# A change to a kernel

A Trainium2 kernel in raw Bass. Each change is traced through the code before it is run; then its result is given, and at the end why.

## The inputs

From the reference program:

~~~python
D_MODEL = 1024
BATCH = 1
SEQ = 256
DEPTH = 2
N_EVEN = (DEPTH + 1) // 2
N_ODD = DEPTH // 2
NORM_EPS = 1e-6
SSD_HEAD_DIM = 64
SSD_HEADS = 16
SSD_GROUPS = 2
SSD_HEADS_PER_GROUP = SSD_HEADS // SSD_GROUPS
SSD_STATE = 128
SSD_CHUNK = 128
CONV_WIDTH = 4
D_SSM = SSD_HEADS * SSD_HEAD_DIM
CONV_DIM = D_SSM + 2 * SSD_GROUPS * SSD_STATE
GLA_HEADS = 4
GLA_KEY_DIM = D_MODEL // 2
GLA_VAL_DIM = D_MODEL
GLA_HEAD_K = GLA_KEY_DIM // GLA_HEADS
GLA_HEAD_V = GLA_VAL_DIM // GLA_HEADS
GLA_GATE_RANK = 16
GLA_GATE_NORM = 16.0
GLA_CHUNK = 64
IN_SIZES = (D_SSM, CONV_DIM, SSD_HEADS, GLA_KEY_DIM, GLA_KEY_DIM, GLA_VAL_DIM, GLA_VAL_DIM, GLA_GATE_RANK)
IN_COLS = sum(IN_SIZES)
MIX_WIDTH = D_SSM + GLA_VAL_DIM
MLA_HEADS = 16
MLA_NOPE = 64
MLA_ROPE = 32
MLA_V = 64
MLA_Q_RANK = 384
MLA_KV_RANK = 256
ROPE_THETA = 10000.0
ATTN_BLOCK = 128
FFN_HIDDEN = -(-(8 * D_MODEL) // (3 * 256)) * 256
N_RET_HEADS = 4
RET_HEAD_DIM = 128
RET_WIDTH = N_RET_HEADS * RET_HEAD_DIM
def setup_inputs(seed=0):
    out = dict(first_inputs(seed))
    for name, value in second_inputs(seed + 1).items():
        if name != "x":
            out[name + "_2"] = value
    return out
def setup_inputs(seed=0):
    import zlib
    import numpy as np
    out = dict(_drawn_inputs(seed))
    spreads = {}
    factors = {'ssd_norm': 3.811,
     'gla_gk_b': 2.731,
     'gla_norm': 6.016,
     'mix_norm_odd': 8.0,
     'q_lora_norm': 8.0,
     'kv_lora_norm': 8.0,
     'q_nope_norm': 8.0,
     'q_rope_norm': 8.0,
     'k_nope_norm': 8.0,
     'k_rope_norm': 8.0,
     'ffn_norm': 2.72,
     'ret_norm_g_2': 31.237,
     'pool_scale_2': 22.693,
     'conv_b_pw1_2': 31.591,
     'conv_b_dw_2': 46.308,
     'conv_ln_g_2': 108.736,
     'conv_ln_b_2': 200.0,
     'conv_b_pw2_2': 200.0,
     'mixer_norm_g_2': 2.877,
     'ffn_norm_g_2': 8.0}
    for name, (base, spread) in spreads.items():
        noise = np.random.default_rng([zlib.crc32(name.encode()), seed]).standard_normal(out[name].shape)
        drawn = base * np.exp(spread * noise) if base else spread * noise
        out[name] = jnp.asarray(drawn.astype(out[name].dtype))
    for name, factor in factors.items():
        out[name] = (out[name] * factor).astype(out[name].dtype)
    return out
~~~

## The kernel

This version passes the check below. Parts that the changes do not touch are left out, as marked.

~~~python
from contextlib import ExitStack
import numpy as np
import concourse.bass as bass
from concourse import mybir
F32 = mybir.dt.float32
F32R = mybir.dt.float32r
I32 = mybir.dt.int32
U32 = mybir.dt.uint32
ALU = mybir.AluOpType
ACT = mybir.ActivationFunctionType
AX = mybir.AxisListType.X
P = 128
EPS = 1e-6
NR = 3
NH = 3
CH = 2048
# ... lines 17 to 26 left out
NCOL = _at
C0 = {"ident": (0, 128), "U": (128, 128), "gmask": (256, 128), "reset": (384, 256), "ones": (640, 128),
# ... lines 29 to 34 left out
def weight_plan():
    plan = [("w_in_s", 0, 8, 0, 32)]
    def stationary(w, c0, n):
        return [(w, 0, 8, c0 + 256 * j, 256) for j in range(n // 256)]
    def moving(w, c0, n):
        return [(w, 4 * k, 4, c0 + 512 * j, 512) for j in range(n // 512) for k in range(2)]
    def rows(w, n):
# ... lines 42 to 54 left out
    plan += rows("w_out", 8)[4:] + rows("w_out", 8)[:4] + ffn("0")
# ... lines 56 to 58 left out
    plan += rows("w_o", 4) + ffn("1")
    plan += moving("ret_w_in", 0, 2560) + rows("mix_w_out", 4)[2:] + rows("mix_w_out", 4)[:2] + ffn("2")
    plan += stationary("pw1", 0, 2048)
    plan += rows("pw2", 4) + ffn("3")
# ... lines 63 to 72 left out
STAGES = ("ssd", "ffn0", "mla", "ffn1", "ret", "ffn2", "conf", "ffn3", "end")
EARLY = {CHUNK["w_uq", 0]: CHUNK["up0", 3], CHUNK["w_uq", 1]: CHUNK["up0", 5], CHUNK["w_uq", 2]: CHUNK["up0", 7],
         CHUNK["w_ukv", 0]: CHUNK["up0", 9]}
RING = [n for n in range(len(PLAN)) if n not in EARLY]
PLACE = {n: i for i, n in enumerate(RING)}
ORDER = []
for _n in RING:
# ... lines 80 to 86 stand in the diff
        self.value = {}
        self.again()
    def again(self):
        self.count = {}
        self.latest = {}
    def sig(self, key, *names, by=1):
        n = self.count.get(key, 0) + by
        self.count[key] = n
        for name in names:
            self.value[name] = (self.sems[key], n)
        self.latest[key.split(".")[0]] = (self.sems[key], n)
        return self.sems[key], by
    def at(self, name):
        return self.value.get(name, (None, 0))
# ... lines 101 to 129 left out
        self.arena, self.at = arena, 0
# ... lines 131 to 135 left out
def cut(ap, a, b=None):
    if b is None:
        return ap.rearrange("p (a b) -> p a b", a=a)
    return ap.rearrange("p (a b c) -> p a b c", a=a, b=b)
def bc(ap, shape, axis):
    return ap.unsqueeze(axis).to_broadcast(shape)
def f32(ap):
    return ap.bitcast(F32)
class SsdTiles:
    def __init__(self, arena):
        room = Room(arena)
        self.xbc = room(12 * 259, 12)
        self.xs = room(2048, 2)
        self.bt = room(256, 2)
        self.zs, self.gs, self.v = room(2048, 2), room(2048, 2), room(2048, 2)
        self.q, self.k, self.X, self.U = (room(1024) for _ in range(4))
        self.kend = room(1024, 2)
        self.S = room(1536, 2, 3)
# ... lines 154 to 159 stand in the diff
        small = room(32 * 14)
        self.w2 = room(512)
        a = 12 * 259 + 2304 + 2048
        self.acc = cut(arena[:, a:a + 3072], 12)
        self.xdt = cut(arena[:, 0:2048], 2)
        (self.dtr, self.nabs, self.u, self.w1, self.lw, self.dm, self.e0, self.dt, self.a, self.ea, self.acol,
         self.eac, self.dec) = [small[:, 32 * i:32 * i + 32] for i in range(13)]
class FfnTiles:
    def __init__(self, arena):
# ... lines 169 to 171 left out
        self.dg, self.rb = arena[:, 3072:3328], arena[:, 3328:3584]
        self.rb2 = bc(self.rb, [P, 2, 256], 1)
class MlaTiles:
    def __init__(self, arena):
        room = Room(arena)
        self.c1 = room(NC1)
# ... lines 178 to 190 left out
        self.maskadd = self.c1[:, 0:256]
        self.cos, self.sin = cut(self.c1[:, 256:288], 2), cut(self.c1[:, 288:320], 2)
        self.cosq, self.sinq = room(64, 2), room(64, 2)
        self.swap = self.o[:, 0, :].rearrange("p (t h e) -> p t h e", t=2, h=16)
class RetTiles:
    def __init__(self, arena):
        room = Room(arena)
        self.c2 = room(NC2)
# ... lines 199 to 204 left out
        self.pw = room(512)
# ... lines 206 to 212 left out
    def cst(self, name):
        a, n = C2[name]
        return self.c2[:, a:a + n]
# ... lines 216 to 222 left out
class ConfTiles:
    def __init__(self, arena):
        room = Room(arena)
        self.rows = room(1024)
# ... lines 227 to 234 left out
        self.dg = cut(self.prod[:, 0, :], 2)
        self.diag = room(2048 * len(DIAG_LOADS), 16 * len(DIAG_LOADS))
# ... lines 237 to 242 left out
def build(nc, d_x, d_ws, d_cols, d_c0, d_c1, d_c2, d_gkw2, d_poolw, d_rows, d_pos, d_diag, d_out):
    ctx = ExitStack()
    with ctx:
        def sb(name, shape, dt=F32):
            return ctx.enter_context(nc.sbuf_tensor(name, shape, dt))
        raw = sb("raw", [P, NR, CH])
        whi = sb("whi", [P, NH, CH], F32R)
        wlo = sb("wlo", [P, NH, CH], F32R)
        both = sb("both", [P, SLOTS, 512], F32R)
        ahi, alo = both[:, :, 0:256], both[:, :, 256:512]
        xt = sb("xt", [P, 2, 1024])
        cols = sb("cols", [P, NCOL])
        c0 = sb("c0", [P, NC0])
        st = sb("st", [P, 256])
# ... lines 257 to 266 left out
        keys += ["act.hi", "dve.lo"] + [f"sp.raw{i}" for i in range(NR)] + [f"sp.{n}" for n in LOADS] + ["sp.out"]
        tally = Tally({k: ctx.enter_context(nc.semaphore("s_" + k.replace(".", "_"))) for k in keys})
        sig, at, last = tally.sig, tally.at, tally.last
        spots = {}
        ssd, ffn, mla, ret, conf = (T(arena) for T in (SsdTiles, FfnTiles, MlaTiles, RetTiles, ConfTiles))
        final_g = arena[:, 6144:7168]
        final_x = cut(arena[:, 4096:6144], 2)
        ones = c0[:, C0["ones"][0]:C0["ones"][0] + 128]
        ident = c0[:, 0:128]
        UM = c0[:, C0["U"][0]:C0["U"][0] + 128]
        gmask = c0[:, C0["gmask"][0]:C0["gmask"][0] + 128].bitcast(U32)
        reset = c0[:, C0["reset"][0]:C0["reset"][0] + 256]
        mhalf = st[:, 128:129]
        eps = c0[:, C0["eps"][0]:C0["eps"][0] + 1]
        sc = 96.0 ** -0.5
        mx, sums = st[:, 32:64], st[:, 64:96]
        def col(name, i=0, n=1, parts=P):
            a = COLS[name][0] + i
            return cols[0:parts, a:a + n]
# ... lines 286 to 293 left out
        def raw_part(n):
            return raw[:, LOAD[n] % NR, 0:width(n)]
        def split_parts(n):
            if n in EARLY:
                return early[n]
            i = PLACE[n] % NH
            return whi[:, i, 0:width(n)], wlo[:, i, 0:width(n)]
        def sp_load(e, name, dst, src):
            e.dma_start(dst, src).then_inc(*sig(f"sp.{name}", f"in.{name}", by=16))
        def sp_program(e):
# ... lines 304 to 313 stand in the diff
                if n == CHUNK["w_o", 0]:
                    e.wait_ge(*at("x2.11"))
                    sp_load(e, "c1", mla.c1[:, :], d_c1)
                if n == CHUNK["ret_w_in", 0] + 4:
                    e.wait_ge(*at("x4.11"))
                    sp_load(e, "c2", ret.c2[:, :], d_c2)
                    sp_load(e, "pw", ret.pw, d_poolw)
                    sp_load(e, "pos", ret.pi, d_pos)
                for i in range(len(DIAG_LOADS)):
                    if n == CHUNK["gate2", 3 + i]:
                        if i == 0:
                            e.wait_ge(*at("x5.11"))
                        sp_load(e, DIAG_LOADS[i], conf.diag[:, 16 * i:16 * i + 16, :], d_diag[i].rearrange("p (a b) -> p a b", a=16))
                if n == CHUNK["pw1", 0] + 4:
                    e.wait_ge(*at("x6.11"))
                    sp_load(e, "rows", conf.rows, d_rows[:, 0:1024])
                if n == CHUNK["gate3", 6] + 4:
                    e.wait_ge(*at("x7.11"))
                    sp_load(e, "fg", final_g, d_rows[:, 1024:2048])
                e.wait_ge(*at(f"lo{ORDER[p - NR]}"))
                if n == 4:
                    e.wait_ge(*at("lo1.b"))
                e.dma_start(raw[:, p % NR, 0:width(n)], d_ws[n, :, 0:width(n)]).then_inc(
                    *sig(f"sp.raw{p % NR}", f"raw{n}", by=16))
            for t in range(2):
                e.wait_ge(*at(f"end.{t}"))
                e.dma_start(d_out[0, t * P:(t + 1) * P, :], final_x[:, t, :]).then_inc(
                    *sig("sp.out", f"out.{t}", by=16))
            e.wait_ge(*at("out.1"))
        def pe_program(e):
            ring = Ring(spots)
            def claim(name, b=None, keep=False):
                b, gone = ring.take(name, b, keep)
                if gone:
                    e.wait_ge(*at(gone))
                return banks[b]
# ... lines 350 to 357 left out
            def tr(out, a):
                k = a.shape[0]
                return e.transpose(out, a, ident[0:k, 0:k])
            def stationary(key, n, b, done, first=None, mid=None):
                wh, wl = weights(n)
                for i in range(2):
                    if mid and i == 1:
                        mid()
                    for k in range(8):
                        if n == 1 and i == 0 and k == 4:
                            e.wait_ge(*at("lo1.b"))
# ... lines 369 to 386 left out
            def moving(key, n, bs, ncols, k0, done=None, first=None, mid=None, at_k=2):
                wh, wl = weights(n)
                kk = PLAN[n][2]
                for k in range(kk):
# ... lines 391 to 394 left out
                    for t in range(2):
                        m = mm3(bs[t][:, 0:ncols], ahi[:, k0 + k, 128 * t:128 * t + 128],
# ... lines 397 to 401 left out
            def rows_out(key, s, n, bs, slots, ready, first, final, mid=None):
                wh, wl = weights(n)
                for i, (t, c) in enumerate(((0, 0), (1, 0), (0, 1), (1, 1)) if mid else ((0, 0), (0, 1), (1, 0), (1, 1))):
                    if mid and i == 3:
                        mid()
                    for k, slot in enumerate(slots):
                        if i == 0:
                            e.wait_ge(*at(ready[k]))
                        m = mm3(bs[2 * t + c][:, :], ahi[:, slot, 128 * t:128 * t + 128],
# ... lines 411 to 415 left out
            def turn_half(key, s, c):
                for t in range(2):
                    e.wait_ge(*at(xname(s, t, c)))
                for j in range(4 * c, 4 * c + 4):
                    if j % 2 == 0:
                        b = claim(f"xT{s}.{j // 2}", (j // 2) if s % 2 or not c else j // 2 + 2)
                    for t in range(2):
                        o = 256 * (j % 2) + 128 * t
                        m = tr(b[:, o:o + 128], xt[:, t, 128 * j:128 * j + 128])
                    if j % 2:
                        m.then_inc(*sig(key, f"xT{s}.{j // 2}"))
            def opened(key, n, names, done, s):
                wh, wl = weights(n)
                for k0 in (0, 4):
                    for i in range(2):
# ... lines 431 to 433 left out
                        for k in range(k0, k0 + 4):
                            fs = slice(128 * i, 128 * i + 128)
                            if i == 0:
                                e.wait_ge(*at(f"xlo{s}.{k}"))
                            e.matmul(b[:, :], wh[:, k, fs], both[:, k, :], start=k == 0, stop=k == 7,
                                     skip_group_check=True)
                            m = e.matmul(b[:, 256:512], wl[:, k, fs], ahi[:, k, :], start=False, stop=k == 7,
# ... lines 441 to 456 stand in the diff
                    if ready:
                        e.wait_ge(*at(ready))
                    m2 = min(2, count - j)
                    for i in range(m2):
                        for t in range(2):
                            m = tr(b[:, 256 * i + 128 * t:256 * i + 128 * t + 128], srcs(t, j + i))
                    m.then_inc(*sig(key, f"{name}.{j // 2}"))
            def ssd_stage():
                key, T = "pe.ssd", ssd
# ... lines 466 to 473 stand in the diff
                    for k in range(8):
                        m = mm3(b[0:32, 0:256], wh[:, k, :], wl[:, k, :], ahi[:, k, :], alo[:, k, :], k == 0, k == 7)
                    m.then_inc(*sig(key, "small", "done0"))
                def turn_xs(t, c):
                    b = claim(f"xs{t}{c}")
                    e.wait_ge(*at("conv2"))
                    for i in range(4):
                        m = tr(b[:, 128 * i:128 * i + 128], T.xbc[:, 4 * c + i, 3 + 128 * t:131 + 128 * t])
# ... lines 482 to 496 left out
                def outputs(n):
# ... lines 498 to 502 left out
                    for i in range(4):
                        h = 8 * g + 4 * hh + i
                        m = e.matmul(yb[:, 64 * (4 * hh + i):64 * (4 * hh + i) + 64],
                                     T.M[:, n % 3, 128 * i:128 * i + 128], T.xdt[:, c, 64 * h:64 * h + 64],
# ... lines 507 to 522 left out
                def kend_turn():
                    for t in range(2):
                        b = claim(f"ke{t}")
                        e.wait_ge(*at("ke"))
                        for h in range(4):
                            m = tr(b[:, 128 * h:128 * h + 128], T.U[:, 256 * h + 128 * t:256 * h + 128 * t + 128])
# ... lines 529 to 537 left out
                def states(h):
# ... lines 539 to 543 left out
                    for c in (0, 2, 1):
                        rows = slice(64 * (c % 2), 64 * (c % 2) + 64)
                        m = e.matmul(bb[c % 2][:, 256 * (c // 2):256 * (c // 2) + 256],
                                     T.kend[rows, c // 2, 128 * h:128 * h + 128], T.v[rows, c // 2, vs], start=True,
                                     stop=True)
                    m.then_inc(*sig(key, f"st{h}"))
                def head(h, spot=None):
# ... lines 551 to 554 left out
                    for t in range(2):
                        e.matmul(b[:, 256 * t:256 * t + 256], T.sT[:, 512 * t + 128 * h:512 * t + 128 * h + 128],
                                 T.v[:, t, vs], start=True, stop=True, skip_group_check=True)
                        for c in (2 * t, 2 * t + 1):
                            if c:
                                r0 = 64 * (c % 2)
                                m = e.matmul(b[r0:r0 + 64, 256 * t:256 * t + 256],
# ... lines 562 to 564 left out
                for j in range(6):
                    stationary(key, 1 + j, claim(f"cv{j}"), f"cv{j}", None if j else 0, None if j else small)
                    if j == 0:
                        b = claim("glT")
                        e.wait_ge(*at("gl"))
                        for t in range(2):
                            m = tr(b[:, 32 * t:32 * t + 32], T.glT[0:32, 128 * t:128 * t + 128])
                        m.then_inc(*sig(key, "glT"))
                    if j == 2:
                        gb = [claim("gk0"), claim("gk1")]
                        e.wait_ge(*at("in.w2"))
                        for h in range(4):
                            m = e.matmul(gb[h // 2][:, 256 * (h % 2):256 * (h % 2) + 256],
                                         T.w2[0:16, 128 * h:128 * h + 128], T.glT[0:16, :], start=True, stop=True)
                        m.then_inc(*sig(key, "gk"))
                    if j == 4:
                        b = claim("acol")
                        e.wait_ge(*at("a"))
                        e.wait_ge(*at("in.c0"))
# ... lines 584 to 596 left out
                for c in range(2):
                    bs = [claim(f"v{c}.{t}") for t in range(2)]
# ... lines 599 to 602 left out
                def turn(j):
                    kt = 2 * j if j < 4 else 2 * (j - 4)
                    src = T.gs if j < 4 else T.zs
                    turn_slots(key, f"ot{j}", lambda t, i: src[:, t, 128 * (kt + i):128 * (kt + i) + 128], 2,
                               f"yg{j}" if j < 4 else ("ys" if j == 4 else None), j if j < 2 else None)
                for c in range(4):
                    bs = [claim(f"gz{c}.{t}") for t in range(2)]
# ... lines 610 to 638 left out
                bs = open_out(0)
# ... lines 640 to 646 left out
            def ffn_stage(f):
                s, key = 2 * f + 1, f"pe.ffn{f}"
                def rstd_rows():
                    b = claim(f"f{f}.rb", 4)
                    e.wait_ge(*at(f"f{f}.dg"))
                    e.matmul(b[:, 0:256], ones, ffn.dg, start=True, stop=True).then_inc(*sig(key, f"f{f}.rbm"))
                following = (lambda: turn_half(("pe.mla", "pe.ret")[f], s + 1, 0)) if f < 2 else None
                for j in range(12):
# ... lines 655 to 661 left out
                    if j == 1:
                        bs = open_out(s)
# ... lines 664 to 668 left out
            def mla_stage():
# ... lines 670 to 672 left out
                bs = [claim(f"dq0.{t}", 2 + t) for t in range(2)]
                moving(key, n0, bs, 512, 0, None, 2, lambda: turn_half(key, 2, 1))
                moving(key, n0 + 1, bs, 512, 4, "dqm0", 2)
                bs = [claim(f"dq1.{t}") for t in range(2)]
# ... lines 677 to 756 left out
                bs = open_out(2)
# ... lines 758 to 765 left out
            def ret_stage():
# ... lines 767 to 808 left out
                for i in range(5):
                    bs = [claim(f"rp{i}.{t}", None if i else 2 + t) for t in range(2)]
# ... lines 811 to 832 left out
                for i in range(4):
                    b = claim(f"pw{i}")
                    e.wait_ge(*at(f"yT{i}"))
                    if i == 0:
                        e.wait_ge(*at("in.pw"))
                    e.matmul(b[:, 0:256], T.pw[:, 128 * i:128 * i + 128], T.yT[:, i, :], start=True,
                             stop=True).then_inc(*sig(key, f"pwm{i}"))
                bs = open_out(4)
# ... lines 841 to 849 left out
            def conf_stage():
# ... lines 851 to 894 left out
                def turned(t):
                    for c in range(4):
                        b = claim(f"xT6.{t}{c}", ((0, 1, 2, 3), (6, 7, 0, 1))[t][c])
                        e.wait_ge(*at(f"dg6.{t}"))
                        for j in range(2):
                            m = e.matmul(b[:, 128 * j:128 * j + 128], xt[:, t, 256 * c + 128 * j:256 * c + 128 * j + 128],
                                         T.dg[:, t, :], start=True, stop=True)
                        m.then_inc(*sig(key, f"xT6.{t}{c}"))
                def first_chunk(n):
                    wh, wl = weights(n)
                    bs = [claim(f"p1.0.{i}", 4 + i) for i in range(2)]
                    for t in range(2):
                        s = slice(128 * t, 128 * t + 128)
                        for k in range(8):
# ... lines 909 to 911 left out
                            for i in range(2):
                                fs = slice(128 * i, 128 * i + 128)
                                e.matmul(cut(bs[i], 2)[:, :, s], wh[:, k, fs], cut(both[:, k, :], 2)[:, :, s], start=k == 0,
                                         stop=k == 7, skip_group_check=True)
                                m = e.matmul(bs[i][:, 256 + 128 * t:384 + 128 * t], wl[:, k, fs], ahi[:, k, s], start=False,
# ... lines 917 to 954 left out
        def act_program(e):
            def hi(n):
                if n >= len(PLAN):
                    return
                e.wait_ge(*at(f"raw{n}"))
                if n not in EARLY and PLACE[n] >= NH:
                    e.wait_ge(*at(f"done{RING[PLACE[n] - NH]}"))
                e.activation(split_parts(n)[0], raw_part(n), ACT.Copy).then_inc(*sig("act.hi", f"hi{n}"))
            def run(key, name, out, a, func, **kw):
                e.activation(out, a, func, **kw).then_inc(*sig(key, *([name] if name else [])))
            def own():
                e.wait_ge(*last("act"))
            def squares(key, s, t, c, spot):
                e.wait_ge(*at(xname(s, t, c)))
                i = 2 * t + c
                run(key, f"sq{s}.{t}{c}", banks[spot][:, :], xt[:, t, half(c)], ACT.Square, accum_out=st[:, i:i + 1])
                if s:
                    tally.value[f"out{s - 1}.{t}{c}.gone"] = at(f"sq{s}.{t}{c}")
            def fill_x(key, s, gname, g0, part=range(4)):
                for i in part:
                    e.wait_ge(*at(f"xT{s}.{i}"))
                    for j in range(2):
                        k = 2 * i + j
                        run(key, f"xhi{s}.{k}", ahi[:, k, :], bank(f"xT{s}.{i}")[:, 256 * j:256 * j + 256], ACT.Copy,
                            scale=col(gname, g0 + k))
            def opening(key, s, gname, g0, n):
# ... lines 981 to 983 left out
                hi(n)
# ... lines 985 to 987 left out
            def fill(key, turned, slots, names, gains, free=None):
                e.wait_ge(*at(turned))
                if free is not None:
                    e.wait_ge(*at(f"done{free}"))
                for j, slot in enumerate(slots):
                    kw = {} if gains[j] is None else {"scale": gains[j]}
                    run(key, names[j], ahi[:, slot, :], bank(turned)[:, 256 * j:256 * j + 256], ACT.Copy, **kw)
            def ssd_stage():
                key, T = "act.ssd", ssd
# ... lines 997 to 1008 stand in the diff
                    run(key, f"e{n}", T.M[:, n % 3, :], T.M[:, n % 3, :], ACT.Exp)
                def pv_copy(g):
                    e.wait_ge(*at(f"pvm{g}"))
                    run(key, f"pv{g}", T.pv[:, g, :], bank(f"pv{g}")[:, :], ACT.Copy)
                    tally.value[f"pv{g}.gone"] = at(f"pv{g}")
                def head_squares(h):
                    e.wait_ge(*at(f"o{h}"))
                    for t in range(2):
# ... lines 1017 to 1019 left out
                        run(key, f"osq{h}", T.X[:, 0:256], bank(f"o{h}")[:, 256 * t:256 * t + 256], ACT.Square,
                            accum_out=st[:, i:i + 1])
                for j in range(6):
                    hi(3 + j)
# ... lines 1024 to 1027 left out
                    run(key, None, T.xbc[:, 2 * j:2 * j + 2, 3:259], cut(b[:, :], 2), ACT.Copy)
                    for i in range(2):
                        ft = 2 * j + i
                        run(key, f"acc{ft}", T.acc[:, ft, :], b[:, 256 * i:256 * i + 256], ACT.Identity,
                            scale=col("conv_w", 36 + ft), bias=col("conv_b", ft))
# ... lines 1033 to 1054 left out
                for i, dst in enumerate((T.k, T.k, T.q, T.q)):
                    hi(9 + i)
                    e.wait_ge(*at(f"kq{i}"))
                    run(key, f"kq{i}.gone", dst[:, half(i % 2)], bank(f"kq{i}")[:, :], ACT.Copy)
# ... lines 1059 to 1063 left out
                    else:
                        for c in range(2):
                            e.wait_ge(*at(f"xsT{i - 2}{c}"))
                            run(key, f"xs{i - 2}{c}.gone", T.xs[:, i - 2, half(c)], bank(f"xs{i - 2}{c}")[:, :],
                                ACT.Copy)
                    if i == 3:
                        e.wait_ge(*at("btT"))
                        run(key, "bt", T.bt[:, :, :], cut(bank("bt")[:, 0:256], 2), ACT.Copy)
                        tally.value["bt.gone"] = at("bt")
                for c in range(2):
                    hi(13 + 2 * c)
                    if c == 0:
                        e.wait_ge(*at("cum"))
                        run(key, "g1", T.U, T.X, ACT.Exp, scale=1.0 / 16)
                    else:
                        exps(1)
                        e.wait_ge(*at("Uend"))
                        run(key, "g3", T.U, T.U, ACT.Exp, scale=1.0 / 16)
                        run(key, "g2", T.X, T.X, ACT.Exp, scale=-1.0 / 16)
                    hi(14 + 2 * c)
                    e.wait_ge(*at(f"vm{c}"))
                    for t in range(2):
                        run(key, f"v{c}.{t}.gone", T.v[:, t, half(c)], bank(f"v{c}.{t}")[:, :], ACT.Copy)
# ... lines 1087 to 1095 left out
                for c in range(4):
                    hi(17 + 2 * c)
                    if c < 3:
                        exps(2 * c + 3)
                    if c == 0:
                        for t in range(2):
                            e.wait_ge(*at(f"keT{t}"))
                            run(key, f"kend{t}", T.kend[:, t, :], bank(f"ke{t}")[:, :], ACT.Copy)
# ... lines 1104 to 1109 left out
                    hi(18 + 2 * c)
# ... lines 1111 to 1174 left out
            def mla_stage():
# ... lines 1176 to 1182 left out
                for t in range(2):
                    e.wait_ge(*at(f"r2.{t}"))
                    run(key, f"dq0.{t}.gone", T.cq[:, t, 0:512], bank(f"dq0.{t}")[:, :], ACT.Copy,
                        scale=st[:, 4 + t:5 + t])
# ... lines 1187 to 1192 left out
                for t in range(2):
                    run(key, f"dq1.{t}.gone", T.cq[:, t, 512:672], bank(f"dq1.{t}")[:, 0:160], ACT.Copy,
                        scale=st[:, 4 + t:5 + t])
# ... lines 1196 to 1223 left out
                def turn_heads(hp):
                    e.wait_ge(*at(f"qT{hp}"))
                    run(key, f"qh{hp}", T.qT[0:96, 2 * hp:2 * hp + 2, :], cut(bank(f"qt{hp}")[0:96, :], 2), ACT.Copy,
                        scale=col("qfull", 0, 1, 96))
# ... lines 1228 to 1323 left out
            def conf_stage():
                key, T = "act.conf", conf
                def rounded(t, a, b):
                    for k in range(a, b):
                        e.wait_ge(*at(f"xT6.{t}{k // 2}"))
                        run(key, f"xhi6.{k}.{t}", ahi[:, k, 128 * t:128 * t + 128],
                            bank(f"xT6.{t}{k // 2}")[:, 128 * (k % 2):128 * (k % 2) + 128], ACT.Copy,
                            scale=col("mixer_norm_g", 8 + k))
# ... lines 1332 to 1336 left out
                def products(ft, a, b):
                    for i in range(a, min(b, ON_POOL[ft])):
                        w = 1 + ON_DVE[ft] + i
                        if i == 0:
                            if ft >= 3:
                                e.wait_ge(*at(f"part.gone{ft - 3}"))
                            run(key, f"part{ft}", T.part[:, ft % 3, :], T.up[:, ft, w:w + 256], ACT.Copy,
                                scale=col("w_dw", 8 * w + ft))
# ... lines 1345 to 1347 left out
                        run(key, f"prod{made[0]}", T.prod[:, made[0] % NX, :], T.up[:, ft, w:w + 256], ACT.Copy,
                            scale=col("w_dw", 8 * w + ft))
# ... lines 1350 to 1360 left out
                def first_tap(ft):
                    e.wait_ge(*at(f"up{ft}"))
                    e.wait_ge(*at(f"acc{ft - 3}.gone" if ft >= 3 else "sq6.11"))
                    run(key, f"tap0.{ft}", bank(f"acc{ft}")[:, 0:256], T.up[:, ft, 0:256], ACT.Identity,
                        scale=col("w_dw", ft), bias=col("b_dw", ft))
                for p in range(8):
                    if p:
                        gate(p - 1)
                    hi(CHUNK["pw1", p] + 2)
# ... lines 1370 to 1378 left out
                hi(CHUNK["pw2", 2])
                def turn(t):
                    s = slice(128 * t, 128 * t + 128)
                    for ft in range(8):
                        e.wait_ge(*at(f"ctm{t}{ft // 4}"))
                        run(key, f"cz{ft}.{t}", T.cv[:, ft, s], bank(f"ct{t}{ft // 4}")[:, 128 * (ft % 4):128 * (ft % 4) + 128],
                            ACT.Silu, scale=col("ln_g", ft), bias=col("ln_b", ft))
                        if ft:
                            e.wait_ge(*at(f"cz{ft - 1}.{t}"))
                            run(key, f"chi{ft - 1}.{t}", ahi[:, ft - 1, s], T.cv[:, ft - 1, s], ACT.Copy)
# ... lines 1389 to 1391 left out
                    run(key, f"chi7.{t}", ahi[:, 7, s], T.cv[:, 7, s], ACT.Copy)
                turn(0)
                turn(1)
                hi(CHUNK["pw2", 3])
                hi(CHUNK["pw2", 3] + 1)
# ... lines 1397 to 1405 left out
        def dve_program(e):
            def own():
                e.wait_ge(*last("dve"))
            def lo(n, a=0, b=None):
# ... lines 1410 to 1412 left out
                e.wait_ge(*at(f"hi{n}"))
                h, l = split_parts(n)
                e.tensor_tensor(l[:, a:b], raw_part(n)[:, a:b], f32(h[:, a:b]), ALU.subtract).then_inc(
                    *sig("dve.lo", f"lo{n}"))
            def tt(key, names, out, a, b, op):
                e.tensor_tensor(out, a, b, op).then_inc(*sig(key, *names))
            def ts(key, names, out, a, s1, op0, s2=None, op1=None):
                if op1 is None:
                    e.tensor_scalar(out, a, s1, None, op0).then_inc(*sig(key, *names))
                else:
                    e.tensor_scalar(out, a, s1, s2, op0, op1).then_inc(*sig(key, *names))
            def stt(key, names, out, a, s, b, op0, op1):
                e.scalar_tensor_tensor(out=out, in0=a, scalar=s, in1=b, op0=op0, op1=op1).then_inc(*sig(key, *names))
            def copy(key, names, out, a):
                e.tensor_copy(out, a).then_inc(*sig(key, *names))
            def recip(key, names, a):
                e.reciprocal(a, a).then_inc(*sig(key, *names))
            def sum_squares(key, s, t):
                e.wait_ge(*at(f"sq{s}.{t}1"))
                tt(key, [f"ss{s}.{t}"], st[:, 4 + t:5 + t], st[:, 2 * t:2 * t + 1], st[:, 2 * t + 1:2 * t + 2], ALU.add)
            def fill_x(key, s, gname, g0, part=range(8)):
                for k in part:
                    i, j = k // 2, k % 2
                    e.wait_ge(*at(f"xhi{s}.{2 * i + 1}"))
                    stt(key, [f"xlo{s}.{k}"] + ([f"xT{s}.{i}.gone"] if j else []), alo[:, k, :],
                        bank(f"xT{s}.{i}")[:, 256 * j:256 * j + 256], col(gname, g0 + k), f32(ahi[:, k, :]), ALU.mult,
                        ALU.subtract)
            def fill(key, turned, slots, his, los, gains):
                for j, slot in enumerate(slots):
                    names = [los[j]] + ([turned + ".gone"] if j == len(slots) - 1 else [])
                    src = bank(turned)[:, 256 * j:256 * j + 256]
                    e.wait_ge(*at(his[-1]))
                    if gains[j] is None:
                        tt(key, names, alo[:, slot, :], src, f32(ahi[:, slot, :]), ALU.subtract)
                    else:
                        stt(key, names, alo[:, slot, :], src, gains[j], f32(ahi[:, slot, :]), ALU.mult, ALU.subtract)
            def residual(key, s, t, part=range(2)):
                for c in part:
                    e.wait_ge(*at(f"sum{s}.{t}{c}"))
                    v = xt[:, t, half(c)]
# ... lines 1453 to 1460 left out
                fill_x(key, s, gname, g0, range(4, 8))
                for t in range(2):
                    sum_squares(key, s, t)
                if s % 2:
                    lo(n, 1024, 2048)
            def ssd_stage():
                key, T = "dve.ssd", ssd
# ... lines 1468 to 1478 stand in the diff
                e.wait_ge(*at("in.cols"))
                fill_x(key, 0, "mix_norm_even", 0)
                lo(2)
                e.wait_ge(*at("in.c0"))
                e.wait_ge(*at("small"))
                copy(key, ["gl", "small.gone"], T.glT[0:32, :], bank("small")[0:32, 0:256])
                def conv(j):
# ... lines 1486 to 1490 left out
                def decays(n):
# ... lines 1492 to 1496 left out
                    for i in range(4):
                        h = 16 * c + 8 * g + 4 * hh + i
                        ts(key, [f"d{n}", f"dec{n}.gone"], T.M[:, n % 3, 128 * i:128 * i + 128],
                           bank(f"dec{n}")[:, 128 * i:128 * i + 128], T.acol[:, h:h + 1], ALU.subtract, 0.0, ALU.min)
                def masked(n):
                    c, g, hh = SSD_UNITS[n]
                    m = T.M[:, n % 3, :]
# ... lines 1504 to 1529 left out
                def states(h):
                    s_ = T.S[:, h % 2]
                    e.wait_ge(*at(f"st{h}"))
# ... lines 1533 to 1535 left out
                    copy(key, [], s_[:, 0, :], bank(f"stA{h}")[:, 0:256])
# ... lines 1537 to 1542 left out
                def head(h):
# ... lines 1544 to 1546 left out
                    for t in range(2):
                        i = 12 + 2 * h + t
                        stt(key, [f"yg{h}", f"o{h}.gone"], T.gs[:, t, vs], bank(f"o{h}")[:, 256 * t:256 * t + 256],
                            st[:, i:i + 1], T.gs[:, t, vs], ALU.mult, ALU.mult)
                for j in range(6):
# ... lines 1552 to 1560 left out
                    if j == 1:
                        e.wait_ge(*at("u"))
                        ts(key, ["w1"], T.w1, T.u, 1.0, ALU.add)
                        own()
                        ts(key, [], T.dm, T.w1, 1.0, ALU.subtract)
                        own()
                        ts(key, [], T.e0, T.dm, 0.0, ALU.is_equal)
# ... lines 1568 to 1745 left out
            def mla_stage():
# ... lines 1747 to 1749 left out
                e.wait_ge(*at("in.c1"))
# ... lines 1751 to 1850 left out
            def ret_stage():
# ... lines 1852 to 1873 left out
                def rotate(src, rot, t, name):
                    s4, r4 = cut(src[:, t, :], 4), cut(rot[:, t, :], 4)
                    x1, x2 = s4[:, :, 0:64], s4[:, :, 64:128]
# ... lines 1877 to 1888 left out
                for i in range(5):
                    n = CHUNK["ret_w_in", 2 * i]
                    lo(n + 2)
                    if i == 0:
                        e.wait_ge(*at("in.pos"))
                        e.wait_ge(*at("in.c2"))
# ... lines 1895 to 1962 left out
            def conf_stage():
# ... lines 1964 to 2018 left out
                def normal(t, c):
                    e.wait_ge(*at(f"cr{t}"))
                    ts(key, [f"ln{t}{c}.gone", f"dn{t}{c}"], T.dn[:, t, half(c)], bank(f"ln{t}{c}")[:, :],
                       T.mv[:, 2 * t:2 * t + 1], ALU.subtract, T.mv[:, 2 * t + 1:2 * t + 2], ALU.mult)
                def losses(t, fts):
                    for ft in fts:
                        s = slice(128 * t, 128 * t + 128)
                        e.wait_ge(*at(f"chi{ft}.{t}"))
                        tt(key, [f"clo{ft}.{t}"], alo[:, ft, s], T.cv[:, ft, s], f32(ahi[:, ft, s]), ALU.subtract)
# ... lines 2028 to 2066 left out
                e.wait_ge(*at("in.rows"))
                for t in range(2):
                    tt(key, [], xt[:, t, :], xt[:, t, :], T.rows, ALU.add)
# ... lines 2070 to 2081 left out
            e.wait_ge(*at("in.fg"))
            for t in range(2):
                e.wait_ge(*at(f"r8.{t}"))
                stt("dve.end", [f"end.{t}"], final_x[:, t, :], xt[:, t, :], st[:, 4 + t:5 + t], final_g, ALU.mult, ALU.mult)
        def pool_program(e):
            e.memset(mhalf, -0.5).then_inc(*sig("pool.ssd"))
            def own():
                e.wait_ge(*last("pool"))
            def tt(key, names, out, a, b, op):
                e.tensor_tensor(out, a, b, op).then_inc(*sig(key, *names))
# ... lines 2092 to 2097 left out
            def rstd_x(key, s):
                for t in range(2):
                    e.wait_ge(*at(f"ss{s}.{t}"))
                    rstd(key, f"r{s}.{t}", st[:, 4 + t:5 + t], 1024)
            def rope(key, x1, x2, tab, ra, rb, name):
                cg1, sg2, cg2, sg1 = tab
                tt(key, [], ra, x2, sg2, ALU.mult)
                tt(key, [], rb, x1, sg1, ALU.mult)
                own()
                tt(key, [], x1, x1, cg1, ALU.mult)
                tt(key, [], x2, x2, cg2, ALU.mult)
                own()
                tt(key, [], x1, x1, ra, ALU.subtract)
                tt(key, [name], x2, x2, rb, ALU.add)
# ... lines 2112 to 2121 stand in the diff
                    e.wait_ge(*at(f"osq{h}"))
                    rstd(key, f"rh{h}", st[:, 12 + 2 * h:14 + 2 * h], 256)
                e.wait_ge(*at("zsq"))
                rstd(key, "rz", st[:, 8:12], 512)
            def mla_stage():
                key, T = "pool.mla", mla
                rstd_x(key, 2)
                e.wait_ge(*at("qsq"))
                rstd(key, "mla.rq", st[:, 8:10], 384)
                e.wait_ge(*at("ksq"))
                rstd(key, "mla.rkv", st[:, 10:12], 256)
                rstd(key, "mla.rk", st[:, 12:14], 32)
# ... lines 2134 to 2151 left out
            def rstd_both(f):
                s = 2 * f + 1
                e.wait_ge(*at(f"ss{s}.1"))
                rstd(f"pool.ffn{f}", f"r{s}", st[:, 4:6], 1024)
# ... lines 2156 to 2203 left out
def shape_constants():
    i = np.arange(P)
    c0 = np.zeros((P, NC0), np.float32)
    c0[:, 0:128] = np.eye(P)
    c0[:, 128:256] = i[:, None] <= i[None, :]
    c0[:, 256:384] = (i[:, None] <= i[None, :]) & (i[:, None] // 64 == i[None, :] // 64)
    c0[:, 384:640] = (np.arange(256) % 64 != 0)[None, :]
    c0[:, 640:768] = 1.0
    c0[:, 768] = EPS
    c1 = np.zeros((P, NC1), np.float32)
    c1[:, 128:256] = np.where(i[None, :] <= i[:, None], 0.0, -1e30)
    inv = (1.0 / (np.float32(10000.0) ** (np.arange(0, 32, 2, dtype=np.float32) / np.float32(32)))).astype(np.float32)
    ang = (np.arange(256, dtype=np.float32)[:, None] * inv[None, :]).astype(np.float32).astype(np.float64)
    c1[:, 256:288] = np.cos(ang).reshape(2, P, 16).transpose(1, 0, 2).reshape(P, 32)
    c1[:, 288:320] = np.sin(ang).reshape(2, P, 16).transpose(1, 0, 2).reshape(P, 32)
    c2 = np.zeros((P, NC2), np.float32)
    lg = np.log1p(-(2.0 ** (-5.0 - np.arange(4))))
    rel = i[None, :] - i[:, None]
    for h in range(4):
        c2[:, 128 * h:128 * h + 128] = np.where(rel >= 0, np.exp(lg[h] * np.maximum(rel, 0)), 0.0) * 128.0 ** -0.5
        c2[:, 512 + h] = np.exp(lg[h] * (127.0 - i)) * 128.0 ** -0.5
        c2[:, 516 + h] = np.exp(lg[h] * (i + 1.0))
# ... lines 2226 to 2234 left out
def pack_inputs(a):
# ... lines 2236 to 2246 left out
    for i in range(4):
        src = ("w_gate", "w_up", "w_down") if i < 2 else ("ffn_w_gate_2", "ffn_w_up_2", "ffn_w_down_2")
# ... lines 2249 to 2251 left out
    for n, (name, k0, kn, c0, cn) in enumerate(PLAN):
        part = w[name][128 * k0:128 * (k0 + kn), c0:c0 + cn].reshape(kn, P, cn)
        ws[n, :, 0:kn * cn] = part.transpose(1, 0, 2).reshape(P, kn * cn)
    cols = np.zeros((P, NCOL), np.float32)
# ... lines 2256 to 2278 left out
    for name, key in (("qfull", "q_nope_norm"), ("kfull", "k_nope_norm")):
# ... lines 2280 to 2284 left out
    rows = np.zeros((P, 2048), np.float32)
# ... lines 2286 to 2294 left out
    c0, c1, c2 = shape_constants()
# ... lines 2296 to 2314 left out
~~~

## The check

Each version is built for the chip and then run in the instruction-level simulator with its race detector on. The run must end, and the outputs must be finite and agree with the reference within bounds. A version can fail by a data race, a semaphore race, a deadlock, NaN or inf, wrong values, a read of memory that it has not written, or a refusal by the build. The simulator fills memory that was never written with NaN and refuses most reads of bytes that still belong to an earlier tile.

## Change 1, to the kernel above

~~~diff
--- before.py
+++ after.py
@@ -80,7 +80,7 @@
     ORDER += [_n] + [m for m, behind in EARLY.items() if behind == _n]
 LOAD = {n: i for i, n in enumerate(ORDER)}
 DIAG_LOADS = tuple(f"diag{i}" for i in range(5))
-LOADS = DIAG_LOADS + ("x0", "x1", "ident", "c0", "cols", "w2", "c1", "c2", "pw", "pos", "rows", "fg")
+LOADS = DIAG_LOADS + ("x0", "x1", "ident", "half1", "c0", "cols", "w2", "c1", "c2", "pw", "pos", "rows", "fg")
 class Tally:
     def __init__(self, sems):
         self.sems = sems
@@ -154,6 +154,7 @@
         self.sT = room(1024)
         self.xdte = room(1024)
         self.M = room(1536, 3)
+        self.dg = cut(self.M[:, 1, 0:256], 2)
         self.pv = room(1024, 2)
         self.cb4 = room(128)
         self.glT = room(256)
@@ -304,10 +305,11 @@
             for t in range(2):
                 sp_load(e, f"x{t}", xt[:, t, :], d_x[0, t * P:(t + 1) * P, :])
             sp_load(e, "ident", ident, d_c0[:, 0:128])
-            for n in (1, 0, 2):
+            sp_load(e, "half1", raw[:, 1, 0:1024], d_ws[1, :, 0:1024])
+            e.dma_start(raw[:, 1, 1024:2048], d_ws[1, :, 1024:2048]).then_inc(*sig("sp.raw1", "raw1", by=16))
+            sp_load(e, "cols", cols[:, :], d_cols)
+            for n in (0, 2):
                 e.dma_start(raw[:, n, 0:width(n)], d_ws[n, :, 0:width(n)]).then_inc(*sig(f"sp.raw{n}", f"raw{n}", by=16))
-                if n == 1:
-                    sp_load(e, "cols", cols[:, :], d_cols)
             sp_load(e, "c0", c0[:, 128:NC0], d_c0[:, 128:NC0])
             sp_load(e, "w2", ssd.w2[0:16, :], d_gkw2)
             for p, n in enumerate(ORDER[3:], 3):
@@ -441,16 +443,6 @@
                                          skip_group_check=True)
                         if k0:
                             m.then_inc(*sig(key, f"{done}.{i}", *([f"done{n}"] if i else [])))
-            def turn_x(key, s, src, ready):
-                bs = [claim(f"xT{s}.{i}") for i in range(4)]
-                for t in range(2):
-                    for c in range(2):
-                        e.wait_ge(*at(ready(t, c)))
-                        for j in range(4 * c, 4 * c + 4):
-                            o = 256 * (j % 2) + 128 * t
-                            m = tr(bs[j // 2][:, o:o + 128], src[:, t, 128 * j:128 * j + 128])
-                            if t == 1 and j % 2:
-                                m.then_inc(*sig(key, f"xT{s}.{j // 2}"))
             def turn_slots(key, name, srcs, count, ready, spot=None):
                 for j in range(0, count, 2):
                     b = claim(f"{name}.{j // 2}", spot)
@@ -466,8 +458,14 @@
                 e.wait_ge(*at("zeros"))
                 for _ in range(9):
                     e.matmul(banks[7][:, 0:256], T.M[:, 0, 0:128], T.M[:, 0, 0:256], start=True, stop=True)
-                e.wait_ge(*at("in.ident"))
-                turn_x(key, 0, T.zs, lambda t, c: f"ssd.xn{t}{c}")
+                bs = [claim(f"xT0.{i}") for i in range(4)]
+                for t in range(2):
+                    e.wait_ge(*at(f"dg0.{t}"))
+                    for k in range(8):
+                        o = 256 * (k % 2) + 128 * t
+                        m = e.matmul(bs[k // 2][:, o:o + 128], xt[:, t, 128 * k:128 * k + 128], T.dg[:, t, :], start=True, stop=True)
+                        if t and k % 2:
+                            m.then_inc(*sig(key, f"xT0.{k // 2}"))
                 def small():
                     b = claim("small")
                     wh, wl = weights(0)
@@ -997,12 +995,11 @@
                 for t in range(2):
                     for c in range(2):
                         squares(key, 0, t, c, 2 * t + c)
-                for t in range(2):
-                    e.wait_ge(*at(f"r0.{t}"))
-                    run(key, f"ssd.xn{t}0", T.zs[:, t, 0:512], xt[:, t, 0:512], ACT.Copy, scale=st[:, 4 + t:5 + t])
-                hi(0)
+                e.wait_ge(*at("raw1"))
+                e.activation(whi[:, 1, 1024:2048], raw[:, 1, 1024:2048], ACT.Copy).then_inc(*sig("act.hi", "hi1.b"))
                 e.wait_ge(*at("in.cols"))
                 fill_x(key, 0, "mix_norm_even", 0)
+                hi(0)
                 hi(2)
                 def exps(n):
                     e.wait_ge(*at(f"d{n}"))
@@ -1468,11 +1465,12 @@
                 e.memset(T.M[:, 0, 0:256], 0.0).then_inc(*sig(key, "zeros"))
                 for t in range(2):
                     sum_squares(key, 0, t)
+                e.wait_ge(*at("in.ident"))
                 for t in range(2):
                     e.wait_ge(*at(f"r0.{t}"))
-                    ts(key, [f"ssd.xn{t}1"], T.zs[:, t, 512:1024], xt[:, t, 512:1024], st[:, 4 + t:5 + t], ALU.mult)
-                e.wait_ge(*at("raw1"))
-                copy(key, ["hi1"], whi[:, 1, :], raw[:, 1, :])
+                    ts(key, [f"dg0.{t}"], T.dg[:, t, :], ident, st[:, 4 + t:5 + t], ALU.mult)
+                e.wait_ge(*at("in.half1"))
+                copy(key, [], whi[:, 1, 0:1024], raw[:, 1, 0:1024])
                 own()
                 e.tensor_tensor(wlo[:, 1, 0:1024], raw[:, 1, 0:1024], f32(whi[:, 1, 0:1024]), ALU.subtract).then_inc(
                     *sig("dve.lo", "lo1"))
@@ -2112,10 +2110,10 @@
             def ssd_stage():
                 key, T = "pool.ssd", ssd
                 rstd_x(key, 0)
+                e.wait_ge(*at("hi1.b"))
+                tt(key, ["lo1.b"], wlo[:, 1, 1024:2048], raw[:, 1, 1024:2048], f32(whi[:, 1, 1024:2048]), ALU.subtract)
                 e.wait_ge(*at("hi0"))
                 tt(key, ["lo0"], wlo[:, 0, 0:256], raw[:, 0, 0:256], f32(whi[:, 0, 0:256]), ALU.subtract)
-                e.wait_ge(*at("hi1"))
-                tt(key, ["lo1.b"], wlo[:, 1, 1024:2048], raw[:, 1, 1024:2048], f32(whi[:, 1, 1024:2048]), ALU.subtract)
                 e.memset(T.xbc[:, :, 0:3], 0.0).then_inc(*sig(key, "zpad"))
                 e.memset(T.sT[:, :], 0.0).then_inc(*sig(key, "zsT"))
                 for h in range(4):
~~~

### Trace

1. The diff, in order.
 - `LOADS` gains "half1", so a semaphore `sp.half1` is added.
 - `SsdTiles` gains `dg`, a view of `M[:, 1, 0:256]` shaped [P, 2, 128].
 - SP loads `raw[:, 1, 0:1024]` under `in.half1` and `raw[:, 1, 1024:2048]` under `raw1`. Then it loads cols, then chunks 0 and 2.
 - `turn_x` is removed. PE now makes `xT0.i` by matmuls of `xt` against `T.dg`, into four claimed banks.
 - ACT loses the `ssd.xn{t}0` runs, gains `hi1.b` on `whi[:, 1, 1024:2048]`, and moves `hi(0)` behind `fill_x`.
 - DVE writes `T.dg` instead of `zs`, and copies only `whi[:, 1, 0:1024]`.
 - Pool does `lo1.b` before `lo0`.

2. `half1` on SP. `sp_load` signals `sp.half1` by 16 under the name `in.half1`, and the keys are made from `LOADS`, so the semaphore exists. The second DMA signals `sp.raw1` by 16 as `raw1`. The halves are disjoint: columns 0–1023 and 1024–2047 of a slot of `CH = 2048`. Chunk 1 is 8 × 256 = 2048 wide, so both source slices are in range. Each semaphore has one DMA in flight.

3. Can slot 1 be refilled too early? At p = 4, `raw[:, 1]` is the target. SP waits for `lo{ORDER[1]}`, which is `lo1`, and at n = 4 for `lo1.b`. Both EARLY insertions and their anchors lie at up0 chunks, far later, so `ORDER[4]` is 4. `lo1` is on DVE behind `in.half1` and the copy. `lo1.b` is on Pool behind `hi1.b`, which ACT issues behind `raw1`. Every reader of both halves and both first loads is thus complete before the second load, and `sp.raw1` goes from 16 to 32 without ambiguity.

4. `T.dg` storage. Counting the rooms: xbc 0–3108, xs to 5156, bt to 5412, zs to 7460, gs to 9508, v to 11556, q/k/X/U to 15652, kend to 16676, S to 18212, sT to 19236, xdte to 20260, M to 21796. `dg` occupies 20772–21028. `acc` is 7460–10532 and `xdt` 0–2048, so neither touches it. The warm-up matmuls read `M[:, 0, 0:256]`, which is 20260–20516.

5. When does M slot 1 get its next writer? `decays(1)` on DVE writes `T.M[:, 1, ...]` from `bank("dec1")`, a PE product later than the nine warm-ups and the sixteen xT0 matmuls. The Trainium skill states that matmuls start and complete in program order, so by the time `dec1` is available the reads of `dg` have ended. The wait lines of `decays` are partly left out, but its operand needs that product.

6. Writers of `dg`. DVE waits for `in.ident`, then `r0.t`, and runs `ts(..., T.dg[:, t, :], ident, st[:, 4 + t:5 + t], ALU.mult)`. All operands are F32 in SBUF and the scalar is [P, 1]. PE waits for `dg0.0` before its t = 0 matmuls and `dg0.1` before t = 1. The removed PE wait on `in.ident` is covered, since `dg0.0` follows that wait on DVE, and PE's later transposes follow `dg0.0`.

7. The matmuls. With k = 0, t = 0: o = 0, bank index 0, `xt[:, 0, 0:128]` as stationary, `dg[:, 0, :]` moving. The product is x.T times diag(r), the transposed normalised tile. With k = 5, t = 1: bank 2, o = 256 + 128 = 384. With k = 7, t = 1: bank 3, columns 384–511. Layout agrees with `fill_x`, which takes `256 * j` for 256 columns. Every matmul has start=True over its own 128 columns and accumulates nothing, so clearing the bank's bits loses nothing. The conf stage uses the same matrix form with matching F32 operands.

8. Bank conflict with the squares? ACT writes Square results to banks `2 * t + c`, so t = 1 writes banks 2 and 3, whereas PE at t = 0 already writes banks 0 to 3. `dg0.0` depends on `r0.0`, which needs only `sq0.01`; that would leave banks 2 and 3 open. On DVE, however, both `sum_squares` calls stand before the dg loop, and the second waits for `sq0.11`, count 4 on `act.ssd`. Hence DVE cannot issue `dg0.0` until all four squares have completed.

9. xt reads by PE. ACT waits for `xname(0, t, c)` before each square; the chain to `dg0.t` passes through those squares, so the load has landed.

10. PE against ACT and DVE reads in `fill_x`. `xT0.0` is signalled at t = 1, k = 1, the last write of bank 0; later PE writes go to banks 1 to 3. Likewise up to bank 3 at k = 7. No read meets an open write.

11. Chunk 1 halves. DVE copies 0:1024, `own()`, then subtracts to `lo1`. ACT produces 1024:2048 as `hi1.b`; Pool waits for it and produces `lo1.b`. In `stationary`, k uses columns 256k, so k = 0–3 lie in the first half, and `if n == 1 and i == 0 and k == 4` waits for `lo1.b`. This orders ACT's new write too. The old name `hi1` has no other printed waiter.

12. Could the new order deadlock? ACT: squares, `raw1`, `hi1.b`, `in.cols`, `fill_x`, `hi(0)`, `hi(2)`. `fill_x` needs PE's xT0, which needs dg0, which needs Pool's `rstd_x`, standing before Pool's waits for `hi1.b` and `hi0`. DVE's `fill_x` needs ACT's xhi only. PE's `small` needs lo0, hence hi0, hence ACT past `fill_x`, whose inputs precede `small` in PE's order. SP issues half1, raw1, cols, raw0 and raw2 with no wait between. SP's p = 3 waits for `lo0`, which needs only raw0. No cycle appears.

13. Removed `zs` writes. `zs` held normalised x only for `turn_x`; the printed later use (`turn`) takes `zs` as the gated values. `act.hi` now counts hi1.b = 1, hi0 = 2; all increments come from ACT in order. Whether left-out lines call `turn_x` or name `hi1` cannot be seen.

14. No fault is found. The riskiest new access is PE's t = 0 write of banks 2 and 3 beside ACT's squares of t = 1; it is closed by DVE's second `sum_squares` wait on `sq0.11` ahead of `dg0.0`. The forecast is a pass.

Verdict before the run: it passes the check (chance of passing: 90 in 100).

### Result

The version passed the check. It also gave the right result on a Trainium2 chip.

## Why change 1 passed

A near version failed with a semaphore race:

~~~text
SemaphoreRace: DVE (I-8329) waits for semaphore $139 s_sp_raw1 >= 16, which can be met by SP (I-56) (incremented it to 16) and also by SP (I-57) (incremented it to 32): on hardware the wait may pass after either.
~~~

From that version to this one:

~~~diff
--- before.py
+++ after.py
@@ -81,5 +81,5 @@
 LOAD = {n: i for i, n in enumerate(ORDER)}
 DIAG_LOADS = tuple(f"diag{i}" for i in range(5))
-LOADS = DIAG_LOADS + ("x0", "x1", "ident", "c0", "cols", "w2", "c1", "c2", "pw", "pos", "rows", "fg")
+LOADS = DIAG_LOADS + ("x0", "x1", "ident", "half1", "c0", "cols", "w2", "c1", "c2", "pw", "pos", "rows", "fg")
 class Tally:
     def __init__(self, sems):
@@ -306,7 +306,6 @@
                 sp_load(e, f"x{t}", xt[:, t, :], d_x[0, t * P:(t + 1) * P, :])
             sp_load(e, "ident", ident, d_c0[:, 0:128])
-            for a in (0, 1024):
-                e.dma_start(raw[:, 1, a:a + 1024], d_ws[1, :, a:a + 1024]).then_inc(
-                    *sig("sp.raw1", "raw1" if a else "raw1.a", by=16))
+            sp_load(e, "half1", raw[:, 1, 0:1024], d_ws[1, :, 0:1024])
+            e.dma_start(raw[:, 1, 1024:2048], d_ws[1, :, 1024:2048]).then_inc(*sig("sp.raw1", "raw1", by=16))
             sp_load(e, "cols", cols[:, :], d_cols)
             for n in (0, 2):
@@ -1471,5 +1470,5 @@
                     e.wait_ge(*at(f"r0.{t}"))
                     ts(key, [f"dg0.{t}"], T.dg[:, t, :], ident, st[:, 4 + t:5 + t], ALU.mult)
-                e.wait_ge(*at("raw1.a"))
+                e.wait_ge(*at("in.half1"))
                 copy(key, [], whi[:, 1, 0:1024], raw[:, 1, 0:1024])
                 own()
~~~

The weakest place is the split load of chunk 1 into slot 1: two SP transfers are in flight together, and DVE wants the first half before the second is needed. In the near version both incremented `sp.raw1`, and DVE waited for `raw1.a`, which is 16. The message says that wait could be met by SP I-56 or by SP I-57.

The Trainium skill's DMA page gives the rule. For a transfer that runs on all 16 engines, as each of these 128-partition loads does, the increment of 16 is the sum of its engines' completions, completion is not FIFO per issuing engine, and two transfers in flight on one semaphore can fill each other's count. On a chip the DVE copy could thus read columns that had not landed (likely; not run).

Here `sp_load(e, "half1", raw[:, 1, 0:1024], d_ws[1, :, 0:1024])` increments `sp.half1`, made from `LOADS`, and DVE waits with `at("in.half1")`. Only the second half's transfer takes `sp.raw1` to 16, for which ACT waits before `hi1.b`.

The next increment, to 32, comes with chunk 4. SP first waits for `lo1` and, by `if n == 4:`, for `lo1.b`. Pool makes `lo1.b` only after `hi1.b`, so ACT's wait is over and both halves have been read.

The trace in hindsight. The forecast was right. Steps 2 and 3 decide it: one semaphore per half, and the refill of slot 1 held behind `lo1` and `lo1.b`.

Step 12 is false in one place: "`lo0`, which needs only raw0". Pool makes `lo0` after `rstd_x`, `hi1.b` and `hi0`, and ACT issues `hi(0)` after `raw1`, `in.cols` and `fill_x`. So `lo0` also needs x0, x1, ident, cols and raw1. SP issues all of these earlier with no wait between, so there is still no cycle.

Step 13 left open whether unprinted lines call `turn_x` or name `hi1`; the pass shows that none breaks the kernel. Step 5 leaned on partly unprinted waits of `decays`; the pass agrees.

To carry over. When one load is split into two transfers in flight together and a reader waits for the first alone, give each transfer its own semaphore, and check that the next increment of each is ordered after every wait on the earlier value, or after the increments which that wait counted.
